# A change to a kernel

A Trainium2 kernel in Tile. Each change is traced through the code before it is run; then its result is given, and at the end why.

## The inputs

From the reference program:

~~~python
D_MODEL = 2048
BATCH = 1
SEQ = 256
DEPTH = 1
N_DIFF_HEADS = 8
DIFF_QK_DIM = 64
DIFF_V_DIM = 2 * DIFF_QK_DIM
N_DSA_HEADS = 8
DSA_HEAD_DIM = 128
N_IDX_HEADS = 16
IDX_DIM = 64
INDEX_TOPK = 256
D_FF = ((8 * D_MODEL // 3 + 255) // 256) * 256
ROPE_THETA = 500000.0
ROPE_FRACTION = 4
Q_BLOCK = 128
ADA_CHUNKS = 6
RMS_EPS = 1e-6
DIFF_Q = N_DIFF_HEADS * 2 * DIFF_QK_DIM
DIFF_K = N_DIFF_HEADS * 2 * DIFF_QK_DIM
DIFF_V = N_DIFF_HEADS * DIFF_V_DIM
DSA_Q = N_DSA_HEADS * DSA_HEAD_DIM
DSA_K = DSA_HEAD_DIM
DSA_V = DSA_HEAD_DIM
IDX_Q = N_IDX_HEADS * IDX_DIM
IDX_K = IDX_DIM
IDX_W = N_IDX_HEADS
PROJ_SIZES = (DIFF_Q, DIFF_K, DIFF_V, DSA_Q, DSA_K, DSA_V, IDX_Q, IDX_K, IDX_W)
PROJ_TOTAL = sum(PROJ_SIZES)
MIX_WIDTH = DIFF_V + N_DSA_HEADS * DSA_HEAD_DIM
kernel_name = "hybrid_diffattn_dsa_swiglu_adaln"
_drawn_inputs = setup_inputs
def setup_inputs(seed: int = 0) -> dict:
    key = jax.random.key(seed)
    ks = jax.random.split(key, 20)
    f32 = jnp.float32
    def nrm(k, shape, scale):
        return jax.random.normal(k, shape, f32) * scale
    def gain(k, shape):
        return 1.0 + 0.05 * jax.random.normal(k, shape, f32)
    x = jax.random.normal(ks[0], (BATCH, SEQ, D_MODEL), f32)
    c = jax.random.normal(ks[1], (BATCH, D_MODEL), f32)
    offset = jax.random.randint(ks[2], (BATCH, 1), 0, 1024, dtype=jnp.int32)
    positions = (jnp.arange(SEQ, dtype=jnp.int32)[None, :] + offset).astype(jnp.int32)
    return {
        "x": x,
        "c": c,
        "positions": positions,
        "w_ada": nrm(ks[3], (DEPTH, D_MODEL, ADA_CHUNKS * D_MODEL), 0.5 * D_MODEL ** -0.5),
        "b_ada": nrm(ks[4], (DEPTH, ADA_CHUNKS * D_MODEL), 0.02),
        "g_attn_pre": gain(ks[5], (DEPTH, D_MODEL)),
        "g_attn_post": gain(ks[6], (DEPTH, D_MODEL)),
        "g_ffn_pre": gain(ks[7], (DEPTH, D_MODEL)),
        "g_ffn_post": gain(ks[8], (DEPTH, D_MODEL)),
        "w_in": nrm(ks[9], (DEPTH, D_MODEL, PROJ_TOTAL), D_MODEL ** -0.5),
        "lambda_q1": nrm(ks[10], (DEPTH, DIFF_QK_DIM), 0.1),
        "lambda_k1": nrm(ks[11], (DEPTH, DIFF_QK_DIM), 0.1),
        "lambda_q2": nrm(ks[12], (DEPTH, DIFF_QK_DIM), 0.1),
        "lambda_k2": nrm(ks[13], (DEPTH, DIFF_QK_DIM), 0.1),
        "g_diff_sub": gain(ks[14], (DEPTH, DIFF_V_DIM)),
        "w_o": nrm(ks[15], (DEPTH, MIX_WIDTH, D_MODEL), MIX_WIDTH ** -0.5),
        "w_gate": nrm(ks[16], (DEPTH, D_MODEL, D_FF), D_MODEL ** -0.5),
        "w_up": nrm(ks[17], (DEPTH, D_MODEL, D_FF), D_MODEL ** -0.5),
        "w_down": nrm(ks[18], (DEPTH, D_FF, D_MODEL), D_FF ** -0.5),
    }
def setup_inputs(seed=0):
    import zlib
    import numpy as np
    out = dict(_drawn_inputs(seed))
    spreads = {}
    factors = {'g_attn_post': 3.584,
     'g_ffn_pre': 2.887,
     'g_ffn_post': 3.92,
     'lambda_q1': 8.0,
     'lambda_q2': 2.864,
     'g_diff_sub': 4.143}
    for name, (base, spread) in spreads.items():
        noise = np.random.default_rng([zlib.crc32(name.encode()), seed]).standard_normal(out[name].shape)
        drawn = base * np.exp(spread * noise) if base else spread * noise
        out[name] = __import__('jax').numpy.asarray(drawn.astype(out[name].dtype))
    for name, factor in factors.items():
        out[name] = (out[name] * factor).astype(out[name].dtype)
    return out
~~~

## The kernel

This version passes the check below.

~~~python
import math
from contextlib import ExitStack
import numpy as np
import concourse.bacc as _bacc
import concourse.bass as bass
import concourse.tile as tile
from concourse import mybir
from concourse.bass_utils import run_bass_kernel_spmd as _run
from concourse.masks import make_identity
from concourse._compat import with_exitstack
F32 = mybir.dt.float32
F32R = mybir.dt.float32r
I32 = mybir.dt.int32
BF16 = mybir.dt.bfloat16
AF = mybir.ActivationFunctionType
ALU = mybir.AluOpType
AX = mybir.AxisListType
PSUM = bass.MemoryType.PSUM
P = 128
S = 256
T = 2
D = 2048
KT = D // P
NPROJ = 5456
DFF = 5632
EPS = 1e-6
NEG = -(2.0 ** 100)
TOPK = min(256, S // 4)
C_DQ, C_DK, C_DV, C_SQ, C_SK, C_SV, C_IQ, C_IK, C_IW = (
    0, 1024, 2048, 3072, 4096, 4224, 4352, 5376, 5440)
LAM_INIT = 0.8 - 0.6 * math.exp(-0.3 * 0)
IDX_SCALE = (16 ** -0.5) * (64 ** -0.5)
INV_FREQ = [float(np.float32(500000.0 ** (-(2 * i) / 32.0))) for i in range(16)]
TWO_PI = 2.0 * math.pi
GROUPS = (1, 1, 2, 3, 4, 5)
GA_DVE = ()
F_DVE = ()
A_DVE = ()
RATE = (1, 2)
EARLY_F = False
ATT = 1
RAW = 5
WB = 3
AHEAD = 2
GF_EVERY = 2
NSPLIT = 2
CW1 = 6.28125
CW2 = 0.0019350051879882812
CW3 = TWO_PI - CW1 - CW2
@with_exitstack
def layer(ctx, tc, x, c, positions, w_ada, b_ada, g_attn_pre, g_attn_post, g_ffn_pre,
          g_ffn_post, w_in, lambda_q1, lambda_k1, lambda_q2, lambda_k2, g_diff_sub,
          w_o, w_gate, w_up, w_down, out):
    nc = tc.nc
    PE, DVE, ACT, POOL, SP = nc.tensor, nc.vector, nc.scalar, nc.gpsimd, nc.sync
    uid = [0]
    def nm(s):
        uid[0] += 1
        return f"{s}{uid[0]}"
    const = ctx.enter_context(tc.tile_pool(name="const", bufs=1))
    wp = ctx.enter_context(tc.tile_pool(name="wp", bufs=1))
    big = ctx.enter_context(tc.tile_pool(name="big", bufs=1))
    mmp = ctx.enter_context(tc.tile_pool(name="mmp", bufs=4, space=PSUM))
    trp = ctx.enter_context(tc.tile_pool(name="trp", bufs=3, space=PSUM))
    adp = ctx.enter_context(tc.tile_pool(name="adp", bufs=1, space=PSUM))
    def mm_bank():
        return mmp.tile([P, 512], F32, tag="mm", name=nm("mm"))
    def tr_bank():
        return trp.tile([P, 512], F32, tag="tr", name=nm("tr"))
    def ct(shape, name, dt=F32):
        return const.tile(shape, dt, tag=name, name=name)
    ident = ct([P, P], "ident")
    make_identity(nc, ident)
    ones = ct([P, P], "ones")
    POOL.memset(ones, 1.0)
    nhalf = ct([P, 8], "nhalf")
    POOL.memset(nhalf, -0.5)
    identb = ct([P, P], "identb", BF16)
    DVE.tensor_copy(identb, ident)
    M = ct([P, 384], "mask", BF16)
    POOL.memset(M, 0.0)
    for c0 in (0, 256):
        POOL.affine_select(out=M[:, c0:c0 + P], in_=M[:, c0:c0 + P], pattern=[[-1, P]],
                           compare_op=ALU.is_ge, fill=NEG, base=0, channel_multiplier=1)
    warm = ct([P, 1], "warm")
    ACT.activation(warm, nhalf[:, 0:1], AF.Silu)
    sel = ct([P, 2], "sel")
    for i in range(2):
        DVE.tensor_reduce(sel[:, i:i + 1], ident[:, i::32], axis=AX.X, op=ALU.add)
    b_rows = b_ada[0].rearrange("(r p) -> r p", p=P)
    R1 = ct([64, P], "rows1")
    SP.dma_start(R1[0:16], c[0].rearrange("(r p) -> r p", p=P))
    ACT.dma_start(R1[16:32], g_attn_pre[0].rearrange("(r p) -> r p", p=P))
    ACT.dma_start(R1[32:64], b_rows[0:32])
    xx = big.tile([P, 2, 4096], F32, tag="bigB", name="xx")
    xs = xx[:, 0, :].rearrange("p (t d) -> p t d", t=T)
    xT = xx[:, 1, :].rearrange("p (k q) -> p k q", k=KT)
    xd = x[0].rearrange("(t p) d -> p t d", p=P)
    for t in range(T):
        SP.dma_start(xs[:, t], xd[:, t])
    R2 = ct([49, P], "rows2")
    pos_i = ct([P, T], "pos_i", I32)
    def late_rows():
        SP.dma_start(R2[0:16], g_ffn_pre[0].rearrange("(r p) -> r p", p=P))
        SP.dma_start(R2[16:48], b_rows[48:80])
        SP.dma_start(R2[48:49], g_diff_sub[0:1])
        SP.dma_start(pos_i, positions[0].rearrange("(t p) -> p t", p=P))
    def to_cols(rows, n, name):
        tr = tr_bank()
        PE.transpose(tr[:, :n], rows, ident[:n, :n])
        o = ct([P, n], name)
        DVE.tensor_copy(o, tr[:, :n])
        return o
    cols = to_cols(R1, 64, "cols")
    gA, bA = cols[:, 16:32], cols[:, 32:64]
    csil = ct([P, KT], "csil")
    ACT.activation(csil, cols[:, 0:16], AF.Silu)
    c33 = ct([P, KT, 33], "c33")
    POOL.memset(c33, 0.0)
    DVE.tensor_copy(c33[:, :, 1], csil)
    def rstd(o, ss, n, width):
        t_ = const.tile([P, n], F32, tag=f"rs{n}", name=nm("rs"), bufs=2)
        DVE.tensor_scalar(t_, ss, 1.0 / width, EPS, op0=ALU.mult, op1=ALU.add)
        POOL.tensor_tensor(o, t_, nhalf[:, :n], op=ALU.pow)
    def wload(rows, k0, nk, c0, n):
        raw = wp.tile([P, 2048], F32, tag="raw", name=nm("raw"), bufs=RAW)
        rv = raw[:, :nk * n].rearrange("p (k n) -> p k n", n=n)
        SP.dma_start(rv, rows[k0 * P:(k0 + nk) * P, c0:c0 + n].rearrange("(k p) n -> p k n", p=P))
        parts = {}
        for a in range(0, nk, 2):
            m = min(2, nk - a)
            step = min(n, 1024 // m)
            for b in range(0, n, step):
                w = min(step, n - b)
                hi = wp.tile([P, 1024], F32R, tag="whi", name=nm("whi"), bufs=WB)
                lo = wp.tile([P, 1024], F32R, tag="wlo", name=nm("wlo"), bufs=WB)
                hv = hi[:, :m * w].rearrange("p (k n) -> p k n", n=w)
                lv = lo[:, :m * w].rearrange("p (k n) -> p k n", n=w)
                src = rv[:, a:a + m, b:b + w]
                ACT.activation(hv, src, AF.Copy)
                DVE.tensor_tensor(lv, src, hv.bitcast(F32), op=ALU.subtract)
                for i in range(m):
                    for q in range(0, w, 512):
                        e = min(q + 512, w)
                        parts[k0 + a + i, (b + q) // 512] = (hv[:, i, q:e], lv[:, i, q:e])
        return parts
    def mm3(ps, L, lk, t, whi, wlo, start, stop):
        hi, lo = L[:, 0, lk, t * P:(t + 1) * P], L[:, 1, lk, t * P:(t + 1) * P]
        PE.matmul(ps, lhsT=hi, rhs=whi, start=start, stop=False)
        PE.matmul(ps, lhsT=hi, rhs=wlo, start=False, stop=False)
        PE.matmul(ps, lhsT=lo, rhs=whi, start=False, stop=stop)
    ada_w = w_ada[0]
    modA = ct([P, 2, KT], "modA")
    modF = ct([P, 2, KT], "modF")
    units, loaded, used, after = [], [0], [0], []
    def ada_block(col0s, n, on_pe, finish, brow=None):
        st = {}
        kk = 2048 // n
        nu = KT // kk
        nb = len(col0s)
        def load(b, u):
            if u == 0 and (b == 0 or not on_pe):
                st["acc", b] = wp.tile([P, 512], F32, tag="aacc", name=nm("aacc"), bufs=2)
                if brow is not None:
                    if not on_pe:
                        POOL.memset(st["acc", b], 0.0)
                    SP.dma_start(st["acc", b][0:1], brow)
            raw = wp.tile([P, 2048], F32, tag="raw", name=nm("raw"), bufs=RAW)
            st[b, u] = raw.rearrange("p (k n) -> p k n", n=n)
            SP.dma_start(st[b, u], ada_w[u * kk * P:(u + 1) * kk * P, col0s[b]:col0s[b] + n]
                         .rearrange("(k p) n -> p k n", p=P))
        def use(b, u):
            if u == 0 and b == 0 and on_pe:
                st["ps"] = adp.tile([P, 512], F32, tag="ad", name=nm("ad"))
            for i in range(kk):
                k = u * kk + i
                w = st[b, u][:, i, :]
                if on_pe:
                    j = k % 4
                    extra = brow is not None and j == 0
                    PE.matmul(st["ps"][32 * j:32 * j + 32, :n], lhsT=c33[:, k, 1 - b:33 - b], rhs=w,
                              start=(b == 0 and k < 4), stop=(b == nb - 1 and k >= 12 and not extra),
                              tile_position=(0, 32 * j))
                    continue
                acc = st["acc", b][:, :n]
                if k == 0 and brow is None:
                    DVE.tensor_scalar(acc, w, csil[:, 0:1], None, op0=ALU.mult)
                else:
                    DVE.scalar_tensor_tensor(acc, w, csil[:, k:k + 1], acc, op0=ALU.mult, op1=ALU.add)
            if u == nu - 1 and b == nb - 1:
                if on_pe:
                    acc = st["acc", 0]
                    if brow is not None:
                        PE.matmul(st["ps"][0:32, :n], lhsT=ident[0:1, 0:32], rhs=acc[0:1, :n],
                                  start=False, stop=True, tile_position=(0, 0))
                    ACT.activation(acc[:, :n], st["ps"][:, :n], AF.Copy)
                    after.append(lambda: finish([acc]))
                else:
                    after.append(lambda: finish([st["acc", b] for b in range(nb)]))
        for b in range(nb):
            for u in range(nu):
                units.append((lambda b=b, u=u: load(b, u), lambda b=b, u=u: use(b, u)))
    def ada_loads():
        while loaded[0] < min(len(units), used[0] + AHEAD):
            units[loaded[0]][0]()
            loaded[0] += 1
    def ada_finish():
        while after:
            after.pop(0)()
    def ada_step(n=1):
        ada_finish()
        for _ in range(n):
            ada_loads()
            if used[0] < len(units):
                units[used[0]][1]()
                used[0] += 1
        ada_loads()
    def ada_until(n):
        if used[0] < n:
            ada_step(n - used[0])
        ada_finish()
    def ada_cols(dst, chunk, bcol, g, col, n, on_pe):
        m, k0 = n // P, col // P
        def finish(accs):
            ps = tr_bank()
            for i in range(m):
                if len(accs) == 1:
                    PE.matmul(ps[:, 2 * i:2 * i + 2], lhsT=accs[0][:, i * P:(i + 1) * P], rhs=sel,
                              start=True, stop=True)
                else:
                    for b in range(2):
                        PE.matmul(ps[:, 2 * i + b:2 * i + b + 1], lhsT=accs[b][:, i * P:(i + 1) * P],
                                  rhs=ones[:, 0:1], start=True, stop=True)
            d = dst[:, :, k0:k0 + m]
            DVE.tensor_tensor(d, ps[:, :2 * m].rearrange("p (m b) -> p b m", b=2),
                              bcol.rearrange("p (b k) -> p b k", b=2)[:, :, k0:k0 + m], op=ALU.add)
            DVE.scalar_tensor_tensor(d[:, 1], d[:, 1], 1.0, g[:, k0:k0 + m], op0=ALU.add, op1=ALU.mult)
        ada_block([chunk * D + col, (chunk + 1) * D + col], n, on_pe, finish)
    def ada_gate(G, chunk, col, on_pe):
        c0 = chunk * D + col
        def finish(accs):
            ps = tr_bank()
            PE.matmul(ps, lhsT=ones, rhs=accs[0], start=True, stop=True)
            DVE.tensor_tensor(G[:, col:col + 512], ps, G[:, col:col + 512], op=ALU.mult)
        ada_block([c0], 512, on_pe, finish, b_ada[0:1, c0:c0 + 512])
    ssx = ct([P, T], "ssx")
    rx = ct([P, T], "rx")
    for t in range(T):
        ACT.activation(xx[:, 1, 2048 * t:2048 * t + 2048], xs[:, t], AF.Square, accum_out=ssx[:, t:t + 1])
    rstd(rx, ssx, T, D)
    for t in range(T):
        DVE.tensor_scalar(xs[:, t], xs[:, t], rx[:, t:t + 1], None, op0=ALU.mult)
    for k0 in range(0, KT, 4):
        for t in range(T):
            tr = tr_bank()
            for i in range(4):
                PE.transpose(tr[:, i * P:(i + 1) * P], xs[:, t, (k0 + i) * P:(k0 + i + 1) * P], ident)
            ACT.activation(xT[:, k0:k0 + 4, t * P:(t + 1) * P],
                           tr.rearrange("p (k q) -> p k q", k=4), AF.Copy)
    def make_h(H, src, mod, k, qs=slice(0, S), lk=None, on_act=True):
        lk = k if lk is None else lk
        n = qs.stop - qs.start
        hf = wp.tile([P, S], F32, tag="hf", name=nm("hf"), bufs=2)
        hi, lo = H[:, 0, lk, qs], H[:, 1, lk, qs]
        if on_act:
            ACT.activation(hf[:, :n], src, AF.Identity, bias=mod[:, 0, k:k + 1], scale=mod[:, 1, k:k + 1])
            ACT.activation(hi, hf[:, :n], AF.Copy)
        else:
            ACT.activation(hi, src, AF.Identity, bias=mod[:, 0, k:k + 1], scale=mod[:, 1, k:k + 1])
            DVE.tensor_scalar(hf[:, :n], src, mod[:, 1, k:k + 1], mod[:, 0, k:k + 1],
                              op0=ALU.mult, op1=ALU.add)
        DVE.tensor_tensor(lo, hf[:, :n], hi.bitcast(F32), op=ALU.subtract)
    ph1 = ExitStack()
    pp = ph1.enter_context(tc.tile_pool(name="pp", bufs=1))
    PR = pp.tile([P, T, NPROJ], F32, tag="PR", name="PR")
    Hs = {}
    def group_h(gi, k0, nk):
        H = pp.tile([P, 2, max(GROUPS[gi % 2::2]), S], F32R, tag=f"h{gi % 2}", name=nm("h"))
        for k in range(nk):
            make_h(H, xT[:, k0 + k, :], modA, k0 + k, lk=k)
        Hs[gi] = H
    lam_t = ct([P, 2], "lam_t")
    nlam = ct([P, 1], "nlam")
    def rope(t, c0, heads, d):
        rot = d // 4
        f = rot // 2
        n = heads * rot
        xv = PR[:, t, c0:c0 + heads * d].rearrange("p (h d) -> p h d", d=d)[:, :, :rot] \
            .rearrange("p h (s f) -> p h s f", s=2)
        cst, snt = (cs8, sn8) if f == 8 else (cs, sn)
        m1 = pp.tile([P, P], F32, tag="rp1", name=nm("rp1"), bufs=1)
        m2 = pp.tile([P, P], F32, tag="rp2", name=nm("rp2"), bufs=1)
        v1 = m1[:, :n].rearrange("p (h s f) -> p h s f", s=2, f=f)
        v2 = m2[:, :n].rearrange("p (h s f) -> p h s f", s=2, f=f)
        DVE.tensor_tensor(v1, xv, cst[:, t, None, None, :].to_broadcast([P, heads, 2, f]), op=ALU.mult)
        for s in range(2):
            DVE.tensor_tensor(v2[:, :, s, :], xv[:, :, 1 - s, :],
                               snt[:, t, s, None, :].to_broadcast([P, heads, f]), op=ALU.mult)
        DVE.tensor_tensor(xv, v1, v2, op=ALU.add)
    score = pp.tile([P, 384], F32, tag="score", name="score")
    nsel = pp.tile([P, 384], F32, tag="nsel", name="nsel")
    nselb = pp.tile([P, 384], BF16, tag="nselb", name="nselb")
    iwS = pp.tile([P, T, 16], F32, tag="iwS", name="iwS")
    ikT = pp.tile([P, S], F32, tag="ikT", name="ikT")
    skT = pp.tile([P, S], F32, tag="skT", name="skT")
    SEG = (slice(0, 128), slice(128, 384))
    acc_started = [False]
    def idx_keys():
        ik2 = pp.tile([P, T, 2, 64], F32, tag="on", name="ik2", bufs=2)
        tr = tr_bank()
        for t in range(T):
            src = PR[:, t, C_IK:C_IK + 64]
            DVE.tensor_copy(ik2[:, t], src[:, None, :].to_broadcast([P, 2, 64]))
            DVE.tensor_scalar(iwS[:, t], PR[:, t, C_IW:C_IW + 16], IDX_SCALE, None, op0=ALU.mult)
            PE.transpose(tr[:, t * P:(t + 1) * P], ik2[:, t].rearrange("p a b -> p (a b)"), ident)
        DVE.tensor_copy(ikT, tr[:, :S])
    def to_T(dst_cols, copy_eng=None):
        tr = tr_bank()
        for i, (t, c0) in enumerate(dst_cols):
            PE.transpose(tr[:, i * P:(i + 1) * P], PR[:, t, c0:c0 + P], ident)
        n = len(dst_cols) * P
        o = pp.tile([P, 512], F32, tag="qT", name=nm("qT"), bufs=2)
        ACT.activation(o[:, :n], tr[:, :n], AF.Copy)
        return o
    def idx_pairs(p0):
        st = {}
        def s0():
            st["q"] = to_T([(0, C_IQ + p0 * P), (1, C_IQ + p0 * P),
                            (0, C_IQ + (p0 + 1) * P), (1, C_IQ + (p0 + 1) * P)])
        def pair(j):
            sc = [tr_bank() for _ in range(2)]
            for t in range(T):
                for i in range(2):
                    r = slice(64 * i, 64 * i + 64)
                    PE.matmul(sc[i][:, SEG[t]], lhsT=st["q"][r, (2 * j + t) * P:(2 * j + t + 1) * P],
                              rhs=ikT[r, :P * (t + 1)], start=True, stop=True)
            for i in range(2):
                rl = pp.tile([P, 384], F32, tag="pT", name=nm("rl"), bufs=2)
                ACT.activation(rl, sc[i][:, :384], AF.Relu)
                h = 2 * (p0 + j) + i
                for t in range(T):
                    w = iwS[:, t, h:h + 1]
                    if not acc_started[0]:
                        DVE.tensor_scalar(score[:, SEG[t]], rl[:, SEG[t]], w, None, op0=ALU.mult)
                    else:
                        DVE.scalar_tensor_tensor(score[:, SEG[t]], rl[:, SEG[t]], w,
                                                 score[:, SEG[t]], op0=ALU.mult, op1=ALU.add)
                acc_started[0] = True
        return [s0, lambda: pair(0), lambda: pair(1)]
    jobs, newjobs, active = [], [], []
    def attn_step(admit=1):
        for _ in range(admit):
            if jobs:
                active.append(jobs.pop(0))
        for j in list(active):
            j.pop(0)()
            if not j:
                active.remove(j)
    def top_k():
        m8 = pp.tile([P, T, 8], F32, tag="m8", name="m8")
        def head():
            tr = tr_bank()
            for t in range(T):
                PE.transpose(tr[:, t * P:(t + 1) * P], PR[:, t, C_SK:C_SK + P], ident)
            DVE.tensor_copy(skT, tr[:, :S])
            DVE.tensor_tensor(score, score, M, op=ALU.add)
        def rounds(r0):
            for r in range(r0, r0 + 2):
                for t in range(T):
                    src = (score if r == 0 else nsel)[:, SEG[t]]
                    DVE.max(m8[:, t], src)
                    DVE.match_replace(nsel[:, SEG[t]], m8[:, t], src, NEG)
        def tail():
            DVE.tensor_tensor(nsel, nsel, score, op=ALU.is_equal)
            DVE.tensor_scalar(nselb, nsel, NEG, None, op0=ALU.mult)
        return [head] + [lambda r=r: rounds(r) for r in range(0, TOPK // 8, 2)] + [tail]
    mixT = [None]
    mixed = set()
    def score_banks(mask, mms):
        sc = [tr_bank() for _ in range(2)]
        for i in range(2):
            PE.matmul(sc[i][:, :384], lhsT=identb, rhs=mask, start=True, stop=False)
        for t in range(T):
            for i in range(2):
                l, r = mms(i, t)
                PE.matmul(sc[i][:, SEG[t]], lhsT=l, rhs=r, start=False, stop=(t == T - 1))
        return sc
    def softmax_parts(sc, scale):
        s = pp.tile([P, 2, 384], F32, tag="sc", name=nm("s"), bufs=2)
        mx = pp.tile([P, 2, T], F32, tag="mx", name=nm("mx"), bufs=2)
        l = pp.tile([P, 2, T], F32, tag="l", name=nm("l"), bufs=2)
        for i in range(2):
            for t in range(T):
                DVE.tensor_reduce(mx[:, i, t:t + 1], sc[i][:, SEG[t]], axis=AX.X, op=ALU.max)
            DVE.tensor_scalar(mx[:, i], mx[:, i], -scale, None, op0=ALU.mult)
            for t in range(T):
                ACT.activation(s[:, i, SEG[t]], sc[i][:, SEG[t]], AF.Exp, bias=mx[:, i, t:t + 1],
                               scale=scale, accum_out=l[:, i, t:t + 1])
        return s, l
    def p_T(s2d):
        tr = tr_bank()
        for i in range(3):
            PE.transpose(tr[:, i * P:(i + 1) * P], s2d[:, i * P:(i + 1) * P], ident)
        o = pp.tile([P, 384], F32, tag="pT", name=nm("pT"), bufs=2)
        ACT.activation(o, tr[:, :384], AF.Copy)
        return o
    def dsa_pair(j):
        mt = mixT[0]
        c0 = C_SQ + 2 * j * P
        st = {}
        def s0():
            st["q"] = to_T([(0, c0), (1, c0), (0, c0 + P), (1, c0 + P)])
        def s1():
            qT = st["q"]
            sc = score_banks(nselb, lambda i, t: (qT[:, (2 * i + t) * P:(2 * i + t + 1) * P],
                                                  skT[:, :P * (t + 1)]))
            st["s"], st["l"] = softmax_parts(sc, 128 ** -0.5)
        def s2():
            s, l = st["s"], st["l"]
            DVE.reciprocal(l, l)
            for i in range(2):
                for t in range(T):
                    DVE.tensor_scalar(s[:, i, SEG[t]], s[:, i, SEG[t]], l[:, i, t:t + 1], None,
                                      op0=ALU.mult)
            st["p"] = [p_T(s[:, i]) for i in range(2)]
        def s3():
            o = tr_bank()
            v0, v1 = PR[:, 0, C_SV:C_SV + P], PR[:, 1, C_SV:C_SV + P]
            for i in range(2):
                pT, b = st["p"][i], 256 * i
                PE.matmul(o[:, b:b + P], lhsT=v0, rhs=pT[:, 0:128], start=True, stop=True)
                PE.matmul(o[:, b + P:b + 256], lhsT=v0, rhs=pT[:, 128:256], start=True, stop=False)
                PE.matmul(o[:, b + P:b + 256], lhsT=v1, rhs=pT[:, 256:384], start=False, stop=True)
            k = 8 + 2 * j
            ov = o.rearrange("p (k q) -> p k q", k=2)
            ACT.activation(mt[:, 0, k:k + 2, :], ov, AF.Copy)
            DVE.tensor_tensor(mt[:, 1, k:k + 2, :], ov, mt[:, 0, k:k + 2, :].bitcast(F32),
                              op=ALU.subtract)
            mixed.update((k, k + 1))
        return [s0, s1, s2, s3]
    def diff_head(h):
        mt = mixT[0]
        cq, ck, cv = C_DQ + h * P, C_DK + h * P, C_DV + h * P
        st = {}
        def s0():
            st["qk"] = to_T([(0, cq), (1, cq), (0, ck), (1, ck)])
        def s1():
            qk = st["qk"]
            sc = score_banks(M, lambda i, t: (qk[64 * i:64 * i + 64, t * P:(t + 1) * P],
                                              qk[64 * i:64 * i + 64, 256:256 + P * (t + 1)]))
            st["s"], st["l"] = softmax_parts(sc, 64 ** -0.5)
        def s2():
            s, l = st["s"], st["l"]
            rl = st["rl"] = pp.tile([P, 2, T], F32, tag="rcp", name=nm("rcp"), bufs=4)
            DVE.reciprocal(rl, l)
            w = pp.tile([P, T], F32, tag="w", name=nm("w"), bufs=2)
            DVE.scalar_tensor_tensor(w, l[:, 0, :], nlam, rl[:, 1, :], op0=ALU.mult, op1=ALU.mult)
            for t in range(T):
                DVE.scalar_tensor_tensor(s[:, 0, SEG[t]], s[:, 1, SEG[t]], w[:, t:t + 1],
                                         s[:, 0, SEG[t]], op0=ALU.mult, op1=ALU.add)
            st["a"] = p_T(s[:, 0])
        def s3():
            aT, rl = st["a"], st["rl"]
            v0, v1 = PR[:, 0, cv:cv + P], PR[:, 1, cv:cv + P]
            o = tr_bank()
            PE.matmul(o[:, 0:P], lhsT=aT[:, 0:128], rhs=v0, start=True, stop=True)
            PE.matmul(o[:, P:256], lhsT=aT[:, 128:256], rhs=v0, start=True, stop=False)
            PE.matmul(o[:, P:256], lhsT=aT[:, 256:384], rhs=v1, start=False, stop=True)
            on = st["on"] = pp.tile([P, T, P], F32, tag="on", name=nm("on"), bufs=2)
            ss = pp.tile([P, T], F32, tag="ss", name=nm("ss"), bufs=2)
            for t in range(T):
                ACT.activation(on[:, t], o[:, t * P:(t + 1) * P], AF.Square, scale=rl[:, 0, t:t + 1],
                               accum_out=ss[:, t:t + 1])
            rs = pp.tile([P, T], F32, tag="rsd", name=nm("rsd"), bufs=2)
            rstd(rs, ss, T, P)
            for t in range(T):
                DVE.tensor_scalar(on[:, t], o[:, t * P:(t + 1) * P], rl[:, 0, t:t + 1], rs[:, t:t + 1],
                                  op0=ALU.mult, op1=ALU.mult)
        def s4():
            tr = tr_bank()
            for t in range(T):
                PE.transpose(tr[:, t * P:(t + 1) * P], st["on"][:, t], ident)
            ACT.activation(mt[:, 0, h, :], tr[:, :S], AF.Copy, scale=g08)
            DVE.scalar_tensor_tensor(mt[:, 1, h, :], tr[:, :S], g08, mt[:, 0, h, :].bitcast(F32),
                                     op0=ALU.mult, op1=ALU.subtract)
            mixed.add(h)
        return [s0, s1, s2, s3, s4]
    Ga = big.tile([P, D], F32, tag="Ga", name="Ga")
    def attend(ci):
        c0 = ci * 512
        for t in range(T):
            if ci == 10:
                rope(t, C_IQ + 12 * 64, 5, 64)
            elif ci == 9:
                rope(t, C_IQ + 4 * 64, 8, 64)
            elif ci == 8:
                rope(t, C_IQ, 4, 64)
                rope(t, C_SK, 1, 128)
            elif ci in (6, 7):
                rope(t, c0, 4, 128)
            elif ci < 4:
                rope(t, c0, 8, 64)
        if ci == 10:
            idx_keys()
            newjobs.append(idx_pairs(6))
        elif ci == 9:
            newjobs.extend([idx_pairs(2), idx_pairs(4)])
        elif ci == 8:
            newjobs.extend([idx_pairs(0), top_k()])
        elif ci in (6, 7):
            newjobs.extend([dsa_pair(2 * (ci - 6) + j) for j in range(2)])
        elif ci in (2, 3):
            newjobs.extend([diff_head(4 * (ci - 2) + j) for j in range(4)])
    sizes = GROUPS
    need, k0 = [], 0
    for gi, nk in enumerate(sizes):
        k = k0
        while k < k0 + nk:
            w = next(w for w in (4, 2, 1) if w <= k0 + nk - k)
            ada_cols(modA, 0, bA, gA, k * P, w * P, gi not in A_DVE)
            k += w
        need.append(len(units))
        k0 += nk
    order = (0, 2, 4, 10, 9, 8, 1, 3, 5, 6, 7)
    while used[0] < need[0]:
        units[used[0]][0]()
        units[used[0]][1]()
        used[0] += 1
    loaded[0] = used[0]
    ada_finish()
    group_h(0, 0, sizes[0])
    late_rows()
    cols2 = to_cols(R2, 49, "cols2")
    gF, bF = cols2[:, 0:16], cols2[:, 16:48]
    g08 = ct([P, 1], "g08")
    DVE.tensor_scalar(g08, cols2[:, 48:49], 1.0 - LAM_INIT, None, op0=ALU.mult)
    invf = ct([P, 16], "invf")
    for i in range(16):
        POOL.memset(invf[:, i:i + 1], INV_FREQ[i])
    posf = ct([P, T], "posf")
    DVE.tensor_copy(posf, pos_i)
    ang = ct([P, T, 16], "ang")
    for t in range(T):
        DVE.tensor_scalar(ang[:, t], invf, posf[:, t:t + 1], None, op0=ALU.mult)
    turn_i = ct([P, T, 16], "turn_i", I32)
    turn = ct([P, T, 16], "turn")
    DVE.tensor_scalar(turn, ang, 1.0 / TWO_PI, None, op0=ALU.mult)
    DVE.tensor_copy(turn_i, turn)
    DVE.tensor_copy(turn, turn_i)
    for cw in (CW1, CW2, CW3):
        DVE.scalar_tensor_tensor(ang, turn, -cw, ang, op0=ALU.mult, op1=ALU.add)
    for sgn in (1.0, -1.0):
        DVE.tensor_scalar(turn, ang, sgn * math.pi, sgn * -TWO_PI,
                          op0=ALU.is_gt if sgn > 0 else ALU.is_lt, op1=ALU.mult)
        DVE.tensor_tensor(ang, ang, turn, op=ALU.add)
    DVE.tensor_scalar(ang, ang, 3.1415925, -3.1415925, op0=ALU.min, op1=ALU.max)
    sn = ct([P, T, 2, 16], "sn")
    cs = ct([P, T, 16], "cs")
    ACT.activation(sn[:, :, 1, :], ang, AF.Sin)
    ACT.activation(cs, ang, AF.Sin, scale=0.5)
    DVE.tensor_scalar(sn[:, :, 0, :], sn[:, :, 1, :], -1.0, None, op0=ALU.mult)
    DVE.tensor_tensor(cs, cs, cs, op=ALU.mult)
    DVE.tensor_scalar(cs, cs, -2.0, 1.0, op0=ALU.mult, op1=ALU.add)
    sn8 = ct([P, T, 2, 8], "sn8")
    cs8 = ct([P, T, 8], "cs8")
    DVE.tensor_copy(sn8.rearrange("p t s f -> p (t s) f"),
                    sn.rearrange("p t s f -> p (t s) f")[:, :, ::2])
    DVE.tensor_copy(cs8, cs[:, :, ::2])
    for b in range(4):
        ada_gate(Ga, 2, b * 512, b not in GA_DVE)
    need_ga = len(units)
    for b in range(4):
        ada_cols(modF, 3, bF, gF, b * 512, 512, b not in F_DVE)
        if b == 1:
            need_f1 = len(units)
    need_f2 = len(units)
    k0 = 0
    for gi, nk in enumerate(sizes):
        first, last = gi == 0, gi == len(sizes) - 1
        if last:
            mixT[0] = big.tile([P, 2, KT, S], F32R, tag="bigB", name="mixT")
            tc.keep_in_program_order(SP.dma_start(Ga, g_attn_post[0].partition_broadcast(P)))
        if gi == 2:
            lamv = ct([P, 4, 64], "lamv")
            for i, lv in enumerate((lambda_q1, lambda_k1, lambda_q2, lambda_k2)):
                tc.keep_in_program_order(SP.dma_start(lamv[:, i, :], lv[0].partition_broadcast(P)))
        if gi == 3:
            for i in range(2):
                DVE.tensor_tensor(lamv[:, 2 * i], lamv[:, 2 * i], lamv[:, 2 * i + 1], op=ALU.mult)
                DVE.tensor_reduce(lam_t[:, i:i + 1], lamv[:, 2 * i], axis=AX.X, op=ALU.add)
            ACT.activation(lam_t, lam_t, AF.Exp)
            DVE.scalar_tensor_tensor(nlam, lam_t[:, 1:2], -LAM_INIT, lam_t[:, 0:1],
                                     op0=ALU.add, op1=ALU.subtract)
        W = {1: 2048, 2: 1024}.get(nk, 512)
        spans = [(c, min(W, NPROJ - c)) for c in range(0, NPROJ, W)]
        if last:
            spans = [(512 * ci, min(512, NPROJ - 512 * ci)) for ci in order]
        blocks = [(si, a) for si in range(len(spans)) for a in range(k0, k0 + nk, 4)]
        ns = len(blocks)
        banks = {}
        for bi, (si, a) in enumerate(blocks):
            s0, sw = spans[si]
            tl = wload(w_in[0], a, min(4, k0 + nk - a), s0, sw)
            for b in range(0, sw, 512):
                c0, n = s0 + b, min(512, sw - b)
                if a == k0:
                    banks[c0] = [mm_bank() for _ in range(T)]
                for k in range(a, min(a + 4, k0 + nk)):
                    whi, wlo = tl[k, b // 512]
                    for t in range(T):
                        mm3(banks[c0][t][:, :n], Hs[gi], k - k0, t, whi, wlo, k == k0, k == k0 + nk - 1)
                if a + 4 < k0 + nk:
                    continue
                for t in range(T):
                    dst = PR[:, t, c0:c0 + n]
                    if first:
                        ACT.activation(dst, banks[c0][t][:, :n], AF.Copy)
                    else:
                        DVE.tensor_tensor(dst, banks[c0][t][:, :n], dst, op=ALU.add)
                if last:
                    attend(c0 // 512)
            if last:
                ada_step(RATE[bi % len(RATE)])
                for _ in range(ATT):
                    attn_step()
                jobs.extend(newjobs)
                newjobs.clear()
            else:
                lo_, hi_ = need[gi], need[gi + 1]
                goal = lo_ + -(-(hi_ - lo_) * (bi + 1) // max(1, ns - 2))
                if used[0] < min(goal, hi_):
                    ada_step(min(goal, hi_) - used[0])
                elif bi == ns - 2:
                    ada_until(hi_)
                    group_h(gi + 1, k0 + nk, sizes[gi + 1])
        k0 += nk
    mt = mixT[0]
    ssy = ct([P, T, 4], "ssy")
    ry = ct([P, T], "ry")
    def post(bank, t, ci, G, ss, dst, prev=None):
        cs_ = slice(ci * 512, ci * 512 + 512)
        src = bank
        if prev is not None:
            DVE.tensor_tensor(dst[:, t, cs_], bank, dst[:, t, cs_], op=ALU.add)
            src = dst[:, t, cs_]
        j = wp.tile([P, 512], F32, tag="aacc", name=nm("junk"), bufs=2)
        ACT.activation(j, src, AF.Square, accum_out=ss[:, t, ci:ci + 1])
        DVE.tensor_tensor(dst[:, t, cs_], src, G[:, cs_], op=ALU.mult)
    def tail_pair(rows, L, kbase, nk, cs, banks, side, done):
        blocks = [(a, ci) for a in range(0, nk - 4, 4) for ci in cs]
        for a, ci in blocks:
            for (k, _), (whi, wlo) in wload(rows, kbase + a, 4, ci * 512, 512).items():
                for t in range(T):
                    mm3(banks[ci, t], *L(k - kbase), t, whi, wlo, k == kbase, False)
            side()
        tl = {ci: wload(rows, kbase + nk - 4, 4, ci * 512, 512) for ci in cs}
        for t in range(T):
            for ci in cs:
                for (k, _), (whi, wlo) in tl[ci].items():
                    mm3(banks[ci, t], *L(k - kbase), t, whi, wlo, k == kbase, k == kbase + nk - 1)
            done(t)
    def side():
        ada_step()
        for _ in range(ATT):
            attn_step()
    def need_mix(ks):
        while not mixed.issuperset(ks):
            attn_step()
    banks = {(ci, t): mm_bank() for ci in (0, 1) for t in range(T)}
    for a in (0, 4, 8, 12):
        need_mix(range(a, a + 4))
        for ci in (0, 1):
            for (k, _), (whi, wlo) in wload(w_o[0], a, 4, ci * 512, 512).items():
                for t in range(T):
                    mm3(banks[ci, t], mt, k, t, whi, wlo, k == 0, k == KT - 1)
            side()
    while jobs or active:
        attn_step()
    ph1.close()
    ph2 = ctx.enter_context(tc.tile_pool(name="ph2", bufs=1))
    x1 = ph2.tile([P, T, D], F32, tag="x1", name="x1")
    for t in range(T):
        tc.keep_in_program_order(SP.dma_start(x1[:, t], xd[:, t]))
    y = ph2.tile([P, T, D], F32, tag="y", name="y")
    ada_until(need_ga)
    for ci in (0, 1):
        for t in range(T):
            post(banks[ci, t], t, ci, Ga, ssy, y)
    H2 = ph2.tile([P, 2, KT, S], F32R, tag="h2", name="h2")
    sst = ct([P, T], "sst")
    ss1 = ct([P, T, 2], "ss1")
    sss = ct([P, T], "sss")
    r1 = ct([P, T], "r1")
    dg = [ph2.tile([P, P], F32, tag=f"dg{t}", name=f"dg{t}") for t in range(T)]
    def h2_tiles(t, k0, k1):
        for k in range(k0, k1, 4):
            tr = tr_bank()
            for i in range(4):
                PE.matmul(tr[:, i * P:(i + 1) * P], lhsT=x1[:, t, (k + i) * P:(k + i + 1) * P],
                          rhs=dg[t], start=True, stop=True)
            for i in range(4):
                make_h(H2, tr[:, i * P:(i + 1) * P], modF, k + i, slice(t * P, (t + 1) * P),
                       on_act=i % 2 == 1)
    def residual(t):
        for ci in (2, 3):
            post(banks[ci, t], t, ci, Ga, ssy, y)
        DVE.tensor_reduce(sst[:, t:t + 1], ssy[:, t], axis=AX.X, op=ALU.add)
        rstd(ry[:, t:t + 1], sst[:, t:t + 1], 1, D)
        for h in range(2):
            hs = slice(1024 * h, 1024 * h + 1024)
            DVE.scalar_tensor_tensor(x1[:, t, hs], y[:, t, hs], ry[:, t:t + 1], x1[:, t, hs],
                                     op0=ALU.mult, op1=ALU.add)
            ACT.activation(y[:, t, hs], x1[:, t, hs], AF.Square, accum_out=ss1[:, t, h:h + 1])
        DVE.tensor_tensor(sss[:, t:t + 1], ss1[:, t, 0:1], ss1[:, t, 1:2], op=ALU.add)
        rstd(r1[:, t:t + 1], sss[:, t:t + 1], 1, D)
        DVE.tensor_scalar(dg[t], ident, r1[:, t:t + 1], None, op0=ALU.mult)
        if t == 0:
            ada_until(need_f1)
        h2_tiles(t, 0, 8)
    banks = {(ci, t): mm_bank() for ci in (2, 3) for t in range(T)}
    ada_until(need_f1) if EARLY_F else None
    tail_pair(w_o[0], lambda k: (mt, k), 0, KT, (2, 3), banks, side, residual)
    Gf = big.tile([P, D], F32, tag="Ga", name="Gf")
    tc.keep_in_program_order(SP.dma_start(Gf, g_ffn_post[0].partition_broadcast(P)))
    ssf = ct([P, T, 4], "ssf")
    NG = (4, 4, 3)
    fc = 0
    for gi, ng in enumerate(NG):
        gT = big.tile([P, 2, 16, S], F32R, tag="bigB", name=nm("gT"))
        def gslot(k):
            return gT, k
        parts = {}
        if gi == 0:
            part = ph2.tile([P, 4 * NSPLIT, 512], F32, tag="y", name="part")
            for lc in range(NSPLIT):
                for wi, w in enumerate((w_gate, w_up)):
                    banks = [mm_bank() for _ in range(T)]
                    for a in range(0, 8, 4):
                        tl = wload(w[0], a, 4, lc * 512, 512)
                        for t in range(T):
                            for (k, _), (whi, wlo) in tl.items():
                                mm3(banks[t], H2, k, t, whi, wlo, k == 0, k == 7)
                        if used[0] < need_f2:
                            ada_step(min(2, need_f2 - used[0]))
                    for t in range(T):
                        pt = parts[lc, wi, t] = part[:, 4 * lc + 2 * wi + t, :]
                        ACT.activation(pt, banks[t], AF.Copy)
            ada_until(need_f2)
            for t in range(T):
                h2_tiles(t, 8, 16)
            for b in range(4):
                ada_gate(Gf, 5, b * 512, False)
        for lc in range(ng):
            c0 = fc * 512
            sil = []
            for wi, w in enumerate((w_gate, w_up)):
                banks = [mm_bank() for _ in range(T)]
                first = 8 if (lc, wi, 0) in parts else 0
                for a in range(first, KT, 4):
                    for (k, _), (whi, wlo) in wload(w[0], a, 4, c0, 512).items():
                        for t in range(T):
                            mm3(banks[t], H2, k, t, whi, wlo, k == first, k == KT - 1)
                    if (lc > 0 or gi) and (a // 4) % GF_EVERY == 0:
                        ada_step()
                for t in range(T):
                    src = banks[t]
                    if first:
                        src = parts[lc, wi, t]
                        DVE.tensor_tensor(src, banks[t], src, op=ALU.add)
                    if wi == 0:
                        s_ = ph2.tile([P, 512], F32, tag="sil", name=nm("sil"), bufs=3)
                        ACT.activation(s_, src, AF.Silu)
                        sil.append(s_)
                    else:
                        DVE.tensor_tensor(sil[t], src, sil[t], op=ALU.mult)
                        tr = tr_bank()
                        for i in range(4):
                            PE.transpose(tr[:, i * P:(i + 1) * P], sil[t][:, i * P:(i + 1) * P], ident)
                        g, k = gslot(4 * lc)
                        qs = slice(t * P, (t + 1) * P)
                        tv = tr.rearrange("p (k q) -> p k q", k=4)
                        ACT.activation(g[:, 0, k:k + 4, qs], tv, AF.Copy)
                        DVE.tensor_tensor(g[:, 1, k:k + 4, qs], tv,
                                          g[:, 0, k:k + 4, qs].bitcast(F32), op=ALU.subtract)
            fc += 1
        if gi == 0:
            ff = ph2.tile([P, T, D], F32, tag="y", name="ff")
        def partial(bank, t, ci):
            dst = ff[:, t, ci * 512:ci * 512 + 512]
            if gi == 0:
                ACT.activation(dst, bank, AF.Copy)
            else:
                DVE.tensor_tensor(dst, bank, dst, op=ALU.add)
        kbase = (fc - ng) * 4
        nk = ng * 4
        last = gi == len(NG) - 1
        for ci in range(2 if last else 4):
            banks = [mm_bank() for _ in range(T)]
            for a in range(0, nk, 4):
                for (k, _), (whi, wlo) in wload(w_down[0], kbase + a, 4, ci * 512, 512).items():
                    g, gk = gslot(k - kbase)
                    for t in range(T):
                        mm3(banks[t], g, gk, t, whi, wlo, k == kbase, k == kbase + nk - 1)
            for t in range(T):
                if not last:
                    partial(banks[t], t, ci)
                else:
                    post(banks[t], t, ci, Gf, ssf, ff, prev=True)
    od = out[0].rearrange("(t p) d -> p t d", p=P)
    def finish_out(t):
        for ci in (2, 3):
            post(banks[ci, t], t, ci, Gf, ssf, ff, prev=True)
        DVE.tensor_reduce(sst[:, t:t + 1], ssf[:, t], axis=AX.X, op=ALU.add)
        rstd(ry[:, t:t + 1], sst[:, t:t + 1], 1, D)
        for ci in range(4):
            cs_ = slice(ci * 512, ci * 512 + 512)
            DVE.scalar_tensor_tensor(ff[:, t, cs_], ff[:, t, cs_], ry[:, t:t + 1], x1[:, t, cs_],
                                     op0=ALU.mult, op1=ALU.add)
            SP.dma_start(od[:, t, cs_], ff[:, t, cs_])
    banks = {(ci, t): mm_bank() for ci in (2, 3) for t in range(T)}
    tail_pair(w_down[0], gslot, kbase, nk, (2, 3), banks, lambda: None, finish_out)
NAMES = ("x", "c", "positions", "w_ada", "b_ada", "g_attn_pre", "g_attn_post", "g_ffn_pre",
         "g_ffn_post", "w_in", "lambda_q1", "lambda_k1", "lambda_q2", "lambda_k2",
         "g_diff_sub", "w_o", "w_gate", "w_up", "w_down")
def kernel(**inputs):
    arrays = {n: np.ascontiguousarray(inputs[n]) for n in NAMES}
    nc = _bacc.Bacc("TRN2", target_bir_lowering=False, num_devices=1)
    args = [nc.dram_tensor(f"in_{n}_dram", a.shape, mybir.dt.from_np(a.dtype),
                           kind="ExternalInput").ap() for n, a in arrays.items()]
    o = nc.dram_tensor("out_0_dram", (1, S, D), F32, kind="ExternalOutput").ap()
    with tile.TileContext(nc, schedule_with_timeline_sim=True) as tc:
        layer(tc, *args, o)
    r = _run(nc, [{f"in_{n}_dram": a for n, a in arrays.items()}], core_ids=[0])
    return r.results[0]["out_0_dram"]
~~~

## The check

Each version is built for the chip and then run in the instruction-level simulator with its race detector on. The run must end, and the outputs must be finite and agree with the reference within bounds. A version can fail by a data race, a semaphore race, a deadlock, NaN or inf, wrong values, a read of memory that it has not written, or a refusal by the build. The simulator fills memory that was never written with NaN and refuses most reads of bytes that still belong to an earlier tile. Tile gives a tile its slot at its first write; tiles of one tag take their slots in the order in which the code first writes them, while other ready work may be reordered; a deadlock over slots is found when the kernel is built.

## Change 1, to the kernel above

~~~diff
--- before.py
+++ after.py
@@ -32,18 +32,19 @@
 IDX_SCALE = (16 ** -0.5) * (64 ** -0.5)
 INV_FREQ = [float(np.float32(500000.0 ** (-(2 * i) / 32.0))) for i in range(16)]
 TWO_PI = 2.0 * math.pi
-GROUPS = (1, 1, 2, 3, 4, 5)
+GROUPS = (1, 1, 2, 4, 8)
 GA_DVE = ()
-F_DVE = ()
+F_DVE = (2,3)
 A_DVE = ()
 RATE = (1, 2)
 EARLY_F = False
 ATT = 1
+FRATE = 2
 RAW = 5
 WB = 3
 AHEAD = 2
 GF_EVERY = 2
-NSPLIT = 2
+NSPLIT = 3
 CW1 = 6.28125
 CW2 = 0.0019350051879882812
 CW3 = TWO_PI - CW1 - CW2
@@ -88,7 +89,7 @@
     for i in range(2):
         DVE.tensor_reduce(sel[:, i:i + 1], ident[:, i::32], axis=AX.X, op=ALU.add)
     b_rows = b_ada[0].rearrange("(r p) -> r p", p=P)
-    R1 = ct([64, P], "rows1")
+    R1 = wp.tile([64, P], F32, tag="hf", name="rows1", bufs=2)
     SP.dma_start(R1[0:16], c[0].rearrange("(r p) -> r p", p=P))
     ACT.dma_start(R1[16:32], g_attn_pre[0].rearrange("(r p) -> r p", p=P))
     ACT.dma_start(R1[32:64], b_rows[0:32])
@@ -98,7 +99,7 @@
     xd = x[0].rearrange("(t p) d -> p t d", p=P)
     for t in range(T):
         SP.dma_start(xs[:, t], xd[:, t])
-    R2 = ct([49, P], "rows2")
+    R2 = wp.tile([49, P], F32, tag="hf", name="rows2", bufs=2)
     pos_i = ct([P, T], "pos_i", I32)
     def late_rows():
         SP.dma_start(R2[0:16], g_ffn_pre[0].rearrange("(r p) -> r p", p=P))
@@ -158,13 +159,14 @@
         kk = 2048 // n
         nu = KT // kk
         nb = len(col0s)
+        def new_acc(b):
+            st["acc", b] = wp.tile([P, 512], F32, tag="aacc", name=nm("aacc"), bufs=2)
         def load(b, u):
-            if u == 0 and (b == 0 or not on_pe):
-                st["acc", b] = wp.tile([P, 512], F32, tag="aacc", name=nm("aacc"), bufs=2)
-                if brow is not None:
-                    if not on_pe:
-                        POOL.memset(st["acc", b], 0.0)
-                    SP.dma_start(st["acc", b][0:1], brow)
+            if u == 0 and brow is not None and (b == 0 or not on_pe):
+                new_acc(b)
+                if not on_pe:
+                    POOL.memset(st["acc", b], 0.0)
+                SP.dma_start(st["acc", b][0:1], brow)
             raw = wp.tile([P, 2048], F32, tag="raw", name=nm("raw"), bufs=RAW)
             st[b, u] = raw.rearrange("p (k n) -> p k n", n=n)
             SP.dma_start(st[b, u], ada_w[u * kk * P:(u + 1) * kk * P, col0s[b]:col0s[b] + n]
@@ -172,6 +174,8 @@
         def use(b, u):
             if u == 0 and b == 0 and on_pe:
                 st["ps"] = adp.tile([P, 512], F32, tag="ad", name=nm("ad"))
+            if u == 0 and brow is None and not on_pe:
+                new_acc(b)
             for i in range(kk):
                 k = u * kk + i
                 w = st[b, u][:, i, :]
@@ -189,6 +193,8 @@
                     DVE.scalar_tensor_tensor(acc, w, csil[:, k:k + 1], acc, op0=ALU.mult, op1=ALU.add)
             if u == nu - 1 and b == nb - 1:
                 if on_pe:
+                    if brow is None:
+                        new_acc(0)
                     acc = st["acc", 0]
                     if brow is not None:
                         PE.matmul(st["ps"][0:32, :n], lhsT=ident[0:1, 0:32], rhs=acc[0:1, :n],
@@ -208,8 +214,8 @@
         while after:
             after.pop(0)()
     def ada_step(n=1):
-        ada_finish()
         for _ in range(n):
+            ada_finish()
             ada_loads()
             if used[0] < len(units):
                 units[used[0]][1]()
@@ -581,7 +587,7 @@
             mixT[0] = big.tile([P, 2, KT, S], F32R, tag="bigB", name="mixT")
             tc.keep_in_program_order(SP.dma_start(Ga, g_attn_post[0].partition_broadcast(P)))
         if gi == 2:
-            lamv = ct([P, 4, 64], "lamv")
+            lamv = wp.tile([P, 4, 64], F32, tag="hf", name="lamv", bufs=2)
             for i, lv in enumerate((lambda_q1, lambda_k1, lambda_q2, lambda_k2)):
                 tc.keep_in_program_order(SP.dma_start(lamv[:, i, :], lv[0].partition_broadcast(P)))
         if gi == 3:
@@ -731,7 +737,8 @@
             return gT, k
         parts = {}
         if gi == 0:
-            part = ph2.tile([P, 4 * NSPLIT, 512], F32, tag="y", name="part")
+            part = [ph2.tile([P, 8, 512], F32, tag="y", name="part"),
+                    ph2.tile([P, 8, 512], F32, tag="part", name="part2") if NSPLIT > 2 else None]
             for lc in range(NSPLIT):
                 for wi, w in enumerate((w_gate, w_up)):
                     banks = [mm_bank() for _ in range(T)]
@@ -741,9 +748,9 @@
                             for (k, _), (whi, wlo) in tl.items():
                                 mm3(banks[t], H2, k, t, whi, wlo, k == 0, k == 7)
                         if used[0] < need_f2:
-                            ada_step(min(2, need_f2 - used[0]))
+                            ada_step(min(FRATE, need_f2 - used[0]))
                     for t in range(T):
-                        pt = parts[lc, wi, t] = part[:, 4 * lc + 2 * wi + t, :]
+                        pt = parts[lc, wi, t] = part[lc // 2][:, 4 * (lc % 2) + 2 * wi + t, :]
                         ACT.activation(pt, banks[t], AF.Copy)
             ada_until(need_f2)
             for t in range(T):
~~~

### Trace

1. The diff, in order.
 - Constants: `GROUPS = (1, 1, 2, 4, 8)` (tags h0/h1, unit counts), `F_DVE = (2,3)` (modF blocks 2 and 3 on DVE), `FRATE = 2`, `NSPLIT = 3`.
 - `R1`, `R2` and `lamv` move from const to wp tag "hf" (2 slots of 1024 B).
 - `ada_block`: `new_acc(b)`, tag "aacc" (2 slots of 2048 B), moves from load to use when there is no `brow`; for on_pe it moves to just before the evacuation.
 - `ada_step`: `ada_finish()` moves inside the loop.
 - `part` becomes two tiles: 8x512 on tag "y", and a new tag "part". Indices become `part[lc // 2]` and `4 * (lc % 2) + 2 * wi + t`.

2. Groups. 1+1+2+4+8 = 16 = KT. h0 serves gi 0, 2, 4 with depth max(1,2,8) = 8; h1 serves 1 and 3 with depth 4. In the last group k0 = 8, so `k - k0` runs 0..7, inside h0. Each span has blocks a = 8 and a = 12; a = 8 hits `continue`, a = 12 stops at k = 15 and then adds to PR. The banks stay open over both blocks, two of the four "mm" slots. Indices close.

3. Units. Width 128 gives kk = 16, nu = 1, so 2 units; 256 gives 4; 512 gives 8. `need` = [2, 4, 8, 16, 32]. For gi = 2, ns = 6, goals are 10, 12, 14, 16 at bi = 0..3, and bi = 4 takes `elif bi == ns - 2`, so group_h(3) is made. For gi = 3, ns = 11, bi = 8 reaches 32 and bi = 9 makes group_h(4). For gi = 0 and 1, ns = 3, bi = 0 reaches the goal and bi = 1 makes the group. Every H exists before its matmuls.

4. Space. h0+h1 go from 9 to 12 times 2048 B, +6144; const loses 512+512+1024. In bytes with 32 B padding: wp 40960+12288+12288+4096+2048 = 71680; big 32768+8192 = 40960; const about 6656; pp is PR 43648, h 24576, and about 22900 of attention tiles, so about 91136. Sum about 210430. The Trainium skill's SBUF page gives about 208 KiB usable, 212992 B. ph2 holds x1 16384, y 16384, part2 16384, H2 32768, dg 1024, sil 6144 = 89088, below pp, and it opens after `ph1.close()`. It fits, by about 2.5 KiB.

5. Tag hf. First writes in order: R1, hf of group 0, R2, later hf tiles, lamv, hf of group 3. R1 is released by the transpose in `to_cols`, so R2 finds a slot. lamv (1024 B, exactly the slot) is written at gi = 2 and read at gi = 3; meanwhile group_h(3) needs hf tiles. Does lamv starve them? Each hf is released by its own `lo` subtraction, so one slot rotates; the lamv readers on DVE depend on nothing from those tiles. R1's 64 rows and R2's 49 are all written by their DMAs before the transposes. Closed.

6. parts. lc = 0, 1 use part[0] rows 0..7; lc = 2 uses part[1] rows 0..3. All are written by `ACT.activation(pt, banks[t], AF.Copy)` before the reads in the gi = 0 loop, where ng = 4 exceeds 2. `ff` shares tag "y" and is first written after the part[0] reads. Closed.

7. ada accumulators, on_pe. Without brow the acc is taken at the end, written by the ACT copy, read by the finish matmuls. Gates take it at load, with the bias row; at most two are in flight. In `ada_step`, `ada_finish()` now precedes each use, so one block's finish is in the code before the next block's `new_acc` when that next block has no `brow`. Closed for these blocks.

8. The DVE blocks: unlike on_pe, these hold two accs. acc0 is first written at the use of (b=0, u=0), acc1 at (b=1, u=0), and both are live until the finish, whose matmuls read `accs[b]`. The tag has two slots, and `post` also takes one: `j = wp.tile([P, 512], F32, tag="aacc", name=nm("junk"), bufs=2)`. Can a junk tile fall while both accs are held? This needs the count.
 - Gates: units 32..47. modF b=0: 48..55, b=1: 56..63, b=2 (DVE): 64..71, b=3 (DVE): 72..79. need_f1 = 64, need_f2 = 80.
 - Last projection group: used starts at 32; 11 spans x 2 = 22 blocks with RATE 1, 2 alternating add 33. used = 65.
 - w_o for ci 0, 1: `side()` sits in the `for ci` loop, 4 x 2 = 8 calls. used = 73. Units 65..71 close block 2, its finish runs at the start of the eighth `side()`, and unit 72 takes acc0 of block 3.
 - `post` for ci 0, 1 then makes four junks. One slot is held, one is free; each junk is released after its Square. This place passes.
 - `tail_pair` for ci 2, 3: `range(0, 12, 4)` x 2 = 6 blocks, each with `side()`. used = 79. Unit 76 takes acc1 of block 3. Unit 79 is not used yet.

9. Then `done(t)`, that is `residual(0)`, calls `post` for ci 2 and 3. The first junk needs an aacc slot, and both are owned by acc0 and acc1 of block 3. Further in residual, `ada_until(need_f1)` asks for 64 with used = 79, so it steps nothing, and `after` is empty. Unit 79 is used in the first `ada_step(min(FRATE, need_f2 - used[0]))` of the gate section; that appends the finish. Used is then 80, so no later step in that section runs, and the finish is called by `ada_until(need_f2)`, after all parts.

10. Could later work be moved ahead to free the slots? Unit 79's raw is already loaded (AHEAD = 2, loaded = 80), so its four DVE operations are ready and may run early. The finish, however, begins `ps = tr_bank()`, and its matmuls are what read acc0 and acc1. Its "tr" tile comes in the code after those of `h2_tiles(0, 0, 8)` and `h2_tiles(1, 0, 8)`, and tiles of one tag are first written in code order. Those first writes are `PE.matmul(..., rhs=dg[t])`. dg[0] needs r1, which needs sss and ss1, which need x1, which needs ry, which needs `ssy[:, 0]`, whose columns 2 and 3 come from `accum_out` of the Square that writes junk.

11. The ring is therefore: junk's slot waits for the acc release; the release waits for the finish's matmul into tr; that tr tile follows h2_tiles' tr tiles; those wait for dg[0]; dg[0] waits for the junk activation. Three "tr" slots do not help, since the order of first writes is what binds. No input value enters, and all counts are fixed by Python loops.

12. Weighing. Indices, space, hf sharing and parts close. The accumulator change keeps two slots across a point where post wants one, and the ring holds on every schedule that respects tag order. It is met when slots are assigned, before any value could go wrong. The forecast is a deadlock over the aacc slots, found as the kernel is built.

Verdict before the run: it deadlocks (chance of passing: 5 in 100).

### Result

The version deadlocked.

~~~text
DeadlockException: Deadlock detected!
Tile Gf_4406 (needed by I-4407, InstDMACopy from kernel.py::730) is waiting for a slot of tag 'Ga' of pool 'big' (bufs=1); all of that tag's slots are held by Ga_186.
Tile junk845_4260 (needed by I-4261, InstActivation from kernel.py::653) is waiting for a slot of tag 'aacc' of pool 'wp' (bufs=2); all of that tag's slots are held by aacc789_3939, aacc822_4131.
Tile raw912_4634 (needed by I-4635, InstDMACopy from kernel.py::129) is waiting for a slot of tag 'raw' of pool 'wp' (bufs=5); all of that tag's slots are held by raw881_4452, raw888_4490, raw893_4524, raw900_4562, raw905_4596.
Tile whi884_4458 (needed by I-4460, InstActivation from kernel.py::141) is waiting for a slot of tag 'whi' of pool 'wp' (bufs=3); all of that tag's slots are held by whi877_4416, whi879_4420, whi882_4454.
If the tiles on a line above must be live at the same time, raise bufs= for their tag or give some of them another tag.
  line 838, in kernel: with tile.TileContext(nc, schedule_with_timeline_sim=True) as tc:
~~~

## Trying a fix

Steps 8 to 11 found this fault. `junk845_4260` at line 653 is the junk of `post`; `aacc789_3939` and `aacc822_4131` are acc0 and acc1 of modF block 3, from units 72 and 76. The `Gf_4406`, raw and whi lines follow behind it. Unit 79 and its finish must precede the first `residual` post.

~~~diff
--- before.py
+++ after.py
@@ -709,4 +709,6 @@
                        on_act=i % 2 == 1)
     def residual(t):
+        if t == 0:
+            ada_until(need_f2)
         for ci in (2, 3):
             post(banks[ci, t], t, ci, Ga, ssy, y)
~~~

With used = 79, unit 79 runs and the finish takes its tr tile before those of `h2_tiles`, so both aacc slots are freed without needing a junk. The raw of unit 79 is already loaded. No tile or byte is added, and the later gates hold at most two accs and none at the last posts. What remains is risk from code not yet exercised: the finish over two accs, the second part tile, and the new order of projection sums. Chance of passing: 88 in 100.

The patched version passed the check.

The pass confirms that the ring is gone and uncovers no second fault; the patched version was not run on a chip. The patch cures the fault by moving unit 79 and its finish. It leaves `FRATE` without work, as used is 80 before that loop. The cause's "must precede" is too strong: a junk tile on a tag of its own, in `post`, would also break the ring if the space allows.

## Why change 1 failed

The deciding rule is the check's own: tiles of one tag are first written in code order. It binds the junk behind the two accumulators and the finish's tr tile behind those of `h2_tiles`, whatever work is ready. Before the change the junk shared the tag as well, but with `F_DVE = ()` a modF block took one accumulator for both halves, so a slot stayed free.

On a chip. The build stops while the instructions are being ordered, so no program exists and nothing reaches a chip.

The trace in hindsight. Steps 8 to 11 decided it and hold: 32 + 33 + 8 + 6 = 79 units used, two accumulators held, and the finish still to come when `residual(0)` calls `post`. The message confirms the junk and its two holders; it does not print the link through tr and `dg[0]`, which rests on the code and the tag-order rule. The patched version passes with only unit 79 and its finish moved ahead, which agrees with that link, though it does not test it apart from the rest of the ring, and settles the open points on space, hf sharing, group indices and the split `part` as far as the simulator shows.

To carry over. When a change makes a block hold more tiles of a tag at once, count the units used at each later place that takes a scratch tile of the same tag, and check whether the release of the held tiles depends on that scratch tile.
